# A change to a kernel

A Trainium2 kernel in raw Bass. Each change is traced through the code before it is run; then its result is given, and at the end why.

## The inputs

From the reference program:

~~~python
D_MODEL = 1024
BATCH = 1
SEQ = 256
DEPTH = 2
N_EVEN = (DEPTH + 1) // 2
N_ODD = DEPTH // 2
EPS = 1e-6
GRID_W = 64
MEM_LEN = 256
MEM_HEADS = 4
MEM_HEAD_DIM = 64
MEM_WIDTH = MEM_HEADS * MEM_HEAD_DIM
NA_HEADS = 12
NA_HEAD_DIM = 64
NA_WIDTH = NA_HEADS * NA_HEAD_DIM
NA_WIN_ROWS = 8
NA_WIN_COLS = 16
NA_QBLOCK = 16
NA_BAND = 32
GLA_HEADS = 4
GLA_DK = 96
GLA_DV = 192
GLA_KW = GLA_HEADS * GLA_DK
GLA_VW = GLA_HEADS * GLA_DV
GLA_GATE_RANK = 16
GLA_GATE_NORM = 16.0
GLA_CHUNK = 64
D_FF = 2816
N_EXPERTS = 8
TOP_K = 2
D_FF_EXPERT = 3584
MOE_BLOCK = 256
MIX_WIDTH = NA_WIDTH + MEM_WIDTH
EVEN_IN = 3 * NA_WIDTH + MEM_WIDTH
ODD_IN = 2 * GLA_KW + 2 * GLA_VW + 2 * GLA_GATE_RANK + MEM_WIDTH
kernel_name = "hybrid_natten_gla_moe_encoder"
_drawn_inputs = setup_inputs
def setup_inputs(seed: int = 0) -> dict:
    key = jax.random.key(seed)
    ks = iter(jax.random.split(key, 32))
    D = D_MODEL
    def nrm(shape, scale):
        return scale * jax.random.normal(next(ks), shape, jnp.float32)
    def gain(shape):
        return 1.0 + nrm(shape, 0.02)
    return {
        "x": nrm((BATCH, SEQ, D), 1.0),
        "mem": nrm((BATCH, MEM_LEN, D), 1.0),
        "even_norm1": gain((N_EVEN, D)),
        "even_w_in": nrm((N_EVEN, D, EVEN_IN), D ** -0.5),
        "even_rpb": nrm((N_EVEN, NA_HEADS, 2 * NA_WIN_ROWS - 1, 2 * NA_WIN_COLS - 1), 0.2),
        "even_w_out": nrm((N_EVEN, MIX_WIDTH, D), MIX_WIDTH ** -0.5),
        "even_norm2": gain((N_EVEN, D)),
        "even_w_gate": nrm((N_EVEN, D, D_FF), D ** -0.5),
        "even_w_up": nrm((N_EVEN, D, D_FF), D ** -0.5),
        "even_w_down": nrm((N_EVEN, D_FF, D), D_FF ** -0.5),
        "odd_norm1": gain((N_ODD, D)),
        "odd_w_in": nrm((N_ODD, D, ODD_IN), D ** -0.5),
        "odd_w_gk_fwd": nrm((N_ODD, GLA_GATE_RANK, GLA_KW), GLA_GATE_RANK ** -0.5),
        "odd_b_gk_fwd": nrm((N_ODD, GLA_KW), 0.1),
        "odd_w_gk_bwd": nrm((N_ODD, GLA_GATE_RANK, GLA_KW), GLA_GATE_RANK ** -0.5),
        "odd_b_gk_bwd": nrm((N_ODD, GLA_KW), 0.1),
        "odd_g_norm": gain((N_ODD, GLA_DV)),
        "odd_w_out": nrm((N_ODD, MIX_WIDTH, D), MIX_WIDTH ** -0.5),
        "odd_norm2": gain((N_ODD, D)),
        "odd_w_router": nrm((N_ODD, D, N_EXPERTS), D ** -0.5),
        "odd_w_gate": nrm((N_ODD, N_EXPERTS, D, D_FF_EXPERT), D ** -0.5),
        "odd_w_up": nrm((N_ODD, N_EXPERTS, D, D_FF_EXPERT), D ** -0.5),
        "odd_w_down": nrm((N_ODD, N_EXPERTS, D_FF_EXPERT, D), D_FF_EXPERT ** -0.5),
        "mem_norm": gain((D,)),
        "w_mem_kv": nrm((D, 2 * MEM_WIDTH), D ** -0.5),
        "final_norm": gain((D,)),
    }
def setup_inputs(seed=0):
    import zlib
    import numpy as np
    out = dict(_drawn_inputs(seed))
    spreads = {}
    factors = {'even_norm1': 2.964,
     'odd_b_gk_fwd': 17.678,
     'mem_norm': 8.0,
     'final_norm': 21.973,
     'even_norm2': 5.982,
     'odd_w_gk_fwd': 7.024,
     'odd_w_gk_bwd': 8.0,
     'odd_b_gk_bwd': 8.0,
     'odd_g_norm': 59.508,
     'odd_norm2': 8.0,
     'odd_norm1': 2.762}
    for name, (base, spread) in spreads.items():
        noise = np.random.default_rng([zlib.crc32(name.encode()), seed]).standard_normal(out[name].shape)
        drawn = base * np.exp(spread * noise) if base else spread * noise
        out[name] = __import__('jax').numpy.asarray(drawn.astype(out[name].dtype))
    for name, factor in factors.items():
        out[name] = (out[name] * factor).astype(out[name].dtype)
    return out
~~~

## The kernel

This version passes the check below. Parts that the changes do not touch are left out, as marked.

~~~python
from contextlib import ExitStack
import concourse.bass as bass
from concourse import mybir
ALU = mybir.AluOpType
ACT = mybir.ActivationFunctionType
F32 = mybir.dt.float32
F32R = mybir.dt.float32r
I32 = mybir.dt.int32
U32 = mybir.dt.uint32
AX_X = mybir.AxisListType.X
P = 128
D = 1024
T = 256
TT = T // P
KD = D // P
# ... lines 16 to 34 left out
CUT = 3
# ... lines 36 to 62 left out
BY_TOKEN = [(t, n) for t in range(TT) for n in range(2)]
BY_HALF = [(t, n) for n in range(2) for t in range(TT)]
BIAS_A, BIAS_B, BIAS_GROUPS = 4, 6, -(-GRID_W // 7)
def moe_pieces(j):
# ... lines 67 to 74 left out
    (a, i, _), (b, k, _) = found
# ... lines 76 to 124 left out
def build(nc, col, tables, shifts, x, mem, gains, rpb, gate_aug, g_norm, router, mem_kv, even_in, even_out,
          even_gate, even_up, even_down, odd_in, odd_out, exp_gate, exp_up, exp_down, out):
    with ExitStack() as ctx:
        def sb(name, shape, dt=F32):
            return ctx.enter_context(nc.sbuf_tensor(name, shape, dt))
        def sem(name):
            return ctx.enter_context(nc.semaphore(name))
        ps = ctx.enter_context(nc.psum_tensor("ps", [P, 8, 512], F32))
# ... lines 133 to 137 left out
        xt_both = sb("xt_both", [P, KD, 2 * T], F32R)
        xt_hi, xt_lo = xt_both[:, :, 0:T], xt_both[:, :, T:2 * T]
# ... lines 140 to 148 left out
        gain_of = sb("gain_of", [P, 5 * KD])
# ... lines 150 to 162 left out
        rt_gained = sb("rt_gained", [P, KD, E])
# ... lines 164 to 169 left out
        rt_sb = states[:].rearrange("p d k n -> p (d k n)")[:, 0:KD * E].rearrange("p (k e) -> p k e", k=KD)
        with nc.sbuf_tensor("memT", [P, 2, KD, T], F32R) as memT:
# ... lines 172 to 186 left out
        take(2 * KD * T - top[0])
        mem_at = top[0]
        bias = take(NA_HEADS * NDR * GRID_W).rearrange("p (x c) -> p x c", c=GRID_W)
        gain_rows = arena[0:5 * KD, mem_at:mem_at + P]
# ... lines 191 to 227 left out
        pick = take(TT * P).rearrange("p (t s) -> p t s", t=TT)
# ... lines 229 to 234 left out
        gx_hi, gx_lo = xt_hi[:, :, 0:P], xt_lo[:, :, 0:P]
        y_rows = arena[:, r_at + D:r_at + 2 * D]
        row_pick = xt_both[:, 0:TT, P:2 * P]
        y_hi, y_lo = xt_both[:, 2:4, :], xt_both[:, 4:6, :]
        def moe_raw(j):
            flat = {"raw": raw[:].rearrange("p r n -> p (r n)"),
                    "arena": arena[:, ARENA - ARENA_PLACES * HALF:ARENA],
                    "states": states[:].rearrange("p d k n -> p (d k n)")}
            at, pieces = 0, []
            for where, i, halves in moe_pieces(j):
                pieces.append((at, flat[where][:, HALF * i:HALF * (i + halves)]))
                at += HALF * halves
            return pieces
        def cum_ps(d):
            return ps[0:DK, 6 - 2 * d:8 - 2 * d, :].rearrange("p b (n c) -> p (b n) c", c=CH)
        def mixed(pair, p):
            return pair[0][:, p, :] if p < 4 else pair[1][:, (p - 4) // 2, T * (p % 2):T * (p % 2 + 1)]
        def turn_ps(i, b):
            return ps[:, b + 2 if i == 2 else b, :]
        def out0_ps(c, t):
            return ps[:, (0, 1, 6, 7)[2 * c + t], :]
        def o_ps(i, t):
            return ps[:, 6 + i % 2, DV * t:DV * (t + 1)]
        def turned_ps(bank, tokens):
            return ps[:, bank, :].rearrange("p (k t) -> p k t", k=2)[:, :, tokens]
        def out_ps(first_bank, c, t):
            return ps[:, 4 + (first_bank + 2 * c + t) % 4, :]
        top[0] = r_at
        def by_expert():
            return take(TT * E).rearrange("p (t e) -> p t e", t=TT)
        h_turned = arena[:, 0:KD * T].rearrange("p (k t) -> p k t", k=KD)
        r_logit, r_cand, r_rest, r_mask, r_past, r_place = (by_expert() for _ in range(6))
        r_one = take(2 * TT * E).rearrange("p (j t e) -> p j t e", j=2, t=TT)
        r_one1, r_one2 = r_one[:, 0], r_one[:, 1]
        r_prods = take(2 * TT * E).rearrange("p (j t e) -> p j t e", j=2, t=TT)
        r_slot = take(2 * TT).rearrange("p (j t) -> p j t", j=2)
        r_m1, r_m2, r_idx, r_gap, r_gap_exp, r_w1 = (take(TT) for _ in range(6))
        r_over, r_number, r_shift = take(E), take(E), take(E)
# ... lines 273 to 279 left out
        landed = [sem(f"landed_{r}") for r in range(RAW)]
        moe_land = [sem(f"moe_land_{q}") for q in range(MOE_SEMS)]
        hi_ready, lo_ready, slot_done = sem("hi_ready"), sem("lo_ready"), sem("slot_done")
        tables_in, rpb_in, mem_in, x_in, gain_in, gains_in, early_in = (
            sem("tables_in"), sem("rpb_in"), sem("mem_in"), sem("x_in"), sem("gain_in"), sem("gains_in"), sem("early_in"))
        gnorm_in, router_in, gate_w_in, stored = (
            sem("gnorm_in"), sem("router_in"), sem("gate_w_in"), sem("stored"))
        half_ready, zT_ones, at_zeroed = sem("half_ready"), sem("zT_ones"), sem("at_zeroed")
        sumsq_ready, eps_added, rstd_ready, gains_turned, gains_ready = (
            sem("sumsq_ready"), sem("eps_added"), sem("rstd_ready"), sem("gains_turned"), sem("gains_ready"))
        xn_ready = [sem(f"xn_ready_{t}") for t in range(TT)]
        turned, xt_hi_ready, xt_lo_ready = sem("turned"), sem("xt_hi_ready"), sem("xt_lo_ready")
        kv_copied_a, kv_copied_v = sem("kv_copied_a"), sem("kv_copied_v")
        rp_zeroed, rp_parts, bias_mm, bias_ready = sem("rp_zeroed"), sem("rp_parts"), sem("bias_mm"), sem("bias_ready")
        in0_copied_a, in0_copied_v = sem("in0_copied_a"), sem("in0_copied_v")
        scores_done, scores_max, probs_exp, probs_ready, probs_turned, probsT_ready, heads_done = (
            sem("scores_done"), sem("scores_max"), sem("probs_exp"), sem("probs_ready"),
            sem("probs_turned"), sem("probsT_ready"), sem("heads_done"))
        root_spread, root_kept, ff_scaled = sem("root_spread"), sem("root_kept"), sem("ff_scaled")
        mix_hi, mix_lo, out_bank, out_added = sem("mix_hi"), sem("mix_lo"), sem("out_bank"), sem("out_added")
        ff_rest, ff_sum, ff_silu, ff_hid, ff_hi, ff_lo, ff_bank, ff_added = (
            sem("ff_rest"), sem("ff_sum"), sem("ff_silu"), sem("ff_hid"), sem("ff_hi"), sem("ff_lo"), sem("ff_bank"), sem("ff_added"))
        in1_copied_a, in1_copied_v = sem("in1_copied_a"), sem("in1_copied_v")
        root1_spread, root1_kept, rstd2_ready, qm1_ready = (
            sem("root1_spread"), sem("root1_kept"), sem("rstd2_ready"), sem("qm1_ready"))
        gk_zeroed, zT_ready, gate_done, gate_abs, gate_exp, gate_ln, gate_ready = (
            sem("gk_zeroed"), sem("zT_ready"), sem("gate_done"), sem("gate_abs"), sem("gate_exp"),
            sem("gate_ln"), sem("gate_ready"))
        cum_done, blast_ready, decay_ready, exps_done, diff_ready, qk_ready = (
            sem("cum_done"), sem("blast_ready"), sem("decay_ready"),
# ... lines 310 to 315 stand in the diff
        sgn_ready, o_turned = sem("sgn_ready"), sem("o_turned")
        rt_ready, h_turns, h_copied_a, h_copied_v = (
            sem("rt_ready"), sem("h_turns"), sem("h_copied_a"), sem("h_copied_v"))
        dve_own = sem("dve_own")
        logits_done, gap_ready, gap_exp, masks_ready, ranks_done, units_ready = (
            sem("logits_done"), sem("gap_ready"), sem("gap_exp"), sem("masks_ready"),
            sem("ranks_done"), sem("units_ready"))
        silu_ready, hid_ready, hid_turned, hT_hi_ready, hT_lo_ready = (
            sem("silu_ready"), sem("hid_ready"), sem("hid_turned"), sem("hT_hi_ready"), sem("hT_lo_ready"))
        pick_ready, gathered, gx_hi_ready, gx_lo_ready = (
            sem("pick_ready"), sem("gathered"), sem("gx_hi_ready"), sem("gx_lo_ready"))
        slots_cleared, row_ids_in, slots_ready, slots_kept, slots_in = (
            sem("slots_cleared"), sem("row_ids_in"), sem("slots_ready"), sem("slots_kept"), sem("slots_in"))
        y_half, y_ready, slot_known, h_kept, pool_turn2 = (
            sem("y_half"), sem("y_ready"), sem("slot_known"), sem("h_kept"), sem("pool_turn2"))
        pool_turn, rows_kept, rows_known, rows_in = (
            sem("pool_turn"), sem("rows_kept"), sem("rows_known"), sem("rows_in"))
        y_hi_ready, y_lo_ready, y_spread, h_summed = (
            sem("y_hi_ready"), sem("y_lo_ready"), sem("y_spread"), sem("h_summed"))
        h_back = [sem(f"h_back_{t}") for t in range(TT)]
# ... lines 336 to 338 left out
        def _(sp):
            def put(n, src):
                if n >= RAW:
                    sp.wait_ge(lo_ready, n - RAW + 1)
                k, width = src.shape[1], src.shape[2]
                sp.dma_start(raw[:, n % RAW, 0:k * width].rearrange("p (k n) -> p k n", k=k),
                             src).then_inc(landed[n % RAW], 16)
# ... lines 346 to 392 left out
            def expert_loads(base, e, count=UNIT_SLOTS, first_unit=False):
                wg, wu, wd = (w[bass.ds(e, 1)].rearrange("e (k p) f -> p (e k) f", p=P)
                              for w in (exp_gate, exp_up, exp_down))
                src = {}
                for c in range(NC):
                    for half in range(2):
                        cols = slice(FC * c, FC * (c + 1))
                        src[moe_slot("gate", c, half)] = wg[:, 4 * half:4 * half + 4, cols]
                        src[moe_slot("up", c, half)] = wu[:, 4 * half:4 * half + 4, cols]
                        src[moe_slot("down", c, half)] = wd[:, 4 * c + 2 * half:4 * c + 2 * half + 2, :]
                for j in range(count):
# ... lines 404 to 410 left out
                    pieces = moe_raw(j)
                    k = src[j].shape[1] // len(pieces)
                    for i, (_, dst) in enumerate(pieces):
                        sp.dma_start(dst.rearrange("p (k n) -> p k n", k=k),
                                     src[j][:, k * i:k * (i + 1), :]).then_inc(moe_land[j % MOE_SEMS], 16)
# ... lines 416 to 437 left out
        def _(act):
            cut = [0]
            def high_to(last):
                while cut[0] <= last:
# ... lines 442 to 449 left out
                    act.activation(w_hi[:, n % CUT, 0:w], raw[:, n % RAW, 0:w], ACT.Copy).then_inc(hi_ready, 1)
# ... lines 451 to 454 left out
            def mean_squares(i, src, pieces):
                for t, n in pieces:
                    cols = slice(512 * n, 512 * (n + 1))
                    act.activation(xn[:, t, cols], src[:, t, cols], ACT.Square, scale=float(D) ** -0.5,
                                   accum_out=ss[:, TT * i + t, n:n + 1]).then_inc(sumsq_ready, 1)
            def turned_high(i):
                for b in range(4):
                    act.wait_ge(turned, 4 * i + b + 1)
                    for k in (2 * b, 2 * b + 1):
                        ins = act.activation((memT_hi if i == 0 else xt_hi)[:, k, :],
                                             turn_ps(i, b)[:, T * (k % 2):T * (k % 2 + 1)], ACT.Copy,
                                             scale=gain_of[:, KD * i + k:KD * i + k + 1])
                    ins.then_inc(xt_hi_ready, 1)
            def norm(i, src, tokens):
                for t in tokens:
                    k = TT * i + t
                    act.wait_ge(rstd_ready, k + 1)
                    for n in range(2):
                        cols = slice(512 * n, 512 * (n + 1))
                        act.activation(xn[:, t, cols], src[:, t, cols], ACT.Copy,
                                       scale=rstd[:, k:k + 1]).then_inc(xn_ready[t], 1)
            def exps(m):
                for a in range(2):
# ... lines 478 to 481 left out
                    for t in range(TT):
                        src = ps[:, 2 + a, T * t:T * (t + 1)] if PAIRS0[m] >= 6 else s_a[:, a, t, :]
                        act.activation(s_a[:, a, t, :], src, ACT.Exp, bias=stat[:, n, t, 0:1],
                                       accum_out=stat[:, n, t, 1:2]).then_inc(probs_exp, 1)
            def probs_high(m, a):
# ... lines 487 to 490 left out
                act.activation(pT_a[:, a].rearrange("p j q -> p (j q)"), ps[:, 4, :], ACT.Copy).then_inc(probsT_ready, 1)
            def mixed_high(m):
                act.wait_ge(heads_done, 2 * m + 2)
                act.activation(mixed((xt_hi, hT_hi), PAIRS0[m]), ps[:, 5, 0:T], ACT.Copy).then_inc(mix_hi, 1)
            act.wait_ge(mem_in, 16)
            mean_squares(0, mem_sb, BY_TOKEN)
# ... lines 497 to 500 left out
            mean_squares(1, h, BY_TOKEN)
# ... lines 502 to 506 left out
            for b in range(2):
                act.activation(mkT[:, b, :], ps[:, 4 + b, 0:T], ACT.Copy).then_inc(kv_copied_a, 1)
            def in0_copy(b):
                act.wait_ge(slot_done, S_IN0 + 2 * b + 2)
                c = IN0_BLOCKS[b]
                src = ps[:, 0, :]
                if c < 3:
                    dst, src = qkT[:, 4 * c:4 * c + 2, :], src.rearrange("p (i t) -> p i t", i=2)
                elif c == 3:
                    dst = v0[:, 0, 0:512]
                else:
                    dst, src = v0[:, :, 512:768], src.rearrange("p (t n) -> p t n", t=TT)
                act.activation(dst, src, ACT.Copy, scale=float(HEAD) ** -0.5 if c < 2 else 1.0).then_inc(in0_copied_a, 1)
# ... lines 520 to 551 left out
            def second_part(dst, bank):
                act.activation(dst.rearrange("p (j t) -> p j t", j=2), ps[:, bank:bank + 2, T:2 * T],
                               ACT.Copy).then_inc(ff_rest, 1)
            for c in range(FF_N):
# ... lines 556 to 561 left out
                if c == 0:
                    act.wait_ge(root_spread, 1)
                    act.activation(root_row, ps[:, 4, 0:T], ACT.Copy).then_inc(root_kept, 1)
# ... lines 565 to 573 left out
                act.activation(hT_hi[:, c % 2, :], hid[:, c % 2, :], ACT.Copy).then_inc(ff_hi, 1)
                high_to(ff_slot("up", c) + CUT)
            high_to(S_IN1 - 2 + CUT)
            for q, piece in enumerate(BY_TOKEN):
# ... lines 578 to 586 left out
            act.activation(root1_row, ps[:, 6, 0:T], ACT.Copy).then_inc(root1_kept, 1)
            products(I_Q + 1)
            act.activation(qg[0:DK, 0:2, :], pair_of(qg, 0), ACT.Copy, scale=float(DK) ** -0.5).then_inc(in1_copied_a, 1)
# ... lines 590 to 592 left out
            for i in range(4):
                g = glog[:, i // 2, i % 2, :]
                act.wait_ge(gate_abs, i + 1)
                act.activation(g, g, ACT.Exp, scale=-1.0).then_inc(gate_exp, 1)
# ... lines 597 to 601 left out
            act.activation(kg[0:DK, 0:2, :], pair_of(kg, 2), ACT.Copy).then_inc(in1_copied_a, 1)
# ... lines 603 to 605 left out
            for d in range(2):
                for dst, sign in ((qe, 1.0), (ke, -1.0)):
                    act.activation(dst[0:DK, d].rearrange("p (n c) -> p n c", c=CH), cum_ps(d), ACT.Exp,
                                   scale=sign).then_inc(exps_done, 1)
                act.activation(decay[0:DK, d], blast[0:DK, d], ACT.Exp).then_inc(decay_ready, 1)
            def gates_silu(c):
                products(I_G + 2 * c + 1)
                for t in range(TT):
                    ins = act.activation(sg[:, t, 384 * c:384 * (c + 1)], ps[:, 2 * c + t, 0:384], ACT.Silu,
                                         scale=rstd[:, 3 * TT + t:3 * TT + t + 1])
                ins.then_inc(in1_copied_a, 1)
            gates_silu(0)
            for d in range(2):
                act.wait_ge(kd_turned, 2 * d + 2)
                act.activation(kdt[:, d], ps[:, 4 + 2 * d:6 + 2 * d, 0:KW], ACT.Copy).then_inc(kdt_ready, 1)
# ... lines 621 to 629 left out
            def mem1_probs(p):
                for i in (16 + 2 * p, 17 + 2 * p):
# ... lines 632 to 634 left out
                    act.activation(pT_b[:, i % 2].rearrange("p j q -> p (j q)"), ps[:, 6 + i % 2, :],
                                   ACT.Copy).then_inc(probsT_ready, 1)
            def mem1_high(p):
                act.wait_ge(heads_done, 18 + 2 * p)
                act.activation(hT_hi[:, 0, T * p:T * (p + 1)], ps[:, 3, 0:T], ACT.Copy).then_inc(mix_hi, 1)
# ... lines 640 to 647 left out
            act.activation(v1[:, 0, 0:384], ps[:, 0, 0:384], ACT.Copy, scale=rstd2[:, 0:1]).then_inc(in1_copied_a, 1)
# ... lines 649 to 653 left out
            act.activation(v1[:, 0, 384:768], ps[:, 2, 0:384], ACT.Copy, scale=rstd2[:, 0:1]).then_inc(in1_copied_a, 1)
            mem1_high(1)
            high_to(I_V + 3 + CUT)
            def heads_high(b):
                act.wait_ge(o_turned, b + 1)
                act.activation(xt_hi[:, 2 * b:2 * b + 2, :],
                               ps[:, b, :].rearrange("p (k t) -> p k t", k=2), ACT.Copy).then_inc(mix_hi, 1)
            for i in range(GH):
# ... lines 662 to 664 left out
                for t in range(TT):
# ... lines 666 to 668 left out
                    act.activation(junk[:, k % 2, :], o_ps(i, t), ACT.Square, scale=rstd[:, 3 * TT + t:3 * TT + t + 1],
# ... lines 670 to 672 left out
            def h_copy(turns, dst, src):
                act.wait_ge(h_turns, turns)
                act.activation(dst, src, ACT.Copy).then_inc(h_copied_a, 1)
# ... lines 676 to 680 left out
            high_to(S_OUT1 + 2 + CUT)
            act.wait_ge(out_added, 4 + 3)
            mean_squares(4, h, [(0, 1)])
            for t in range(TT):
                cols = slice(P * t, P * (t + 1))
                h_copy(2 + t, h_turned[:, 4:6, cols], turned_ps(2, cols))
            act.wait_ge(out_added, 4 + 4)
            mean_squares(4, h, [(1, 1)])
            high_to(S_MOE - 1 + CUT)
            act.wait_ge(gap_ready, 1)
            act.activation(r_gap_exp, r_gap, ACT.Exp).then_inc(gap_exp, 1)
            def gather_high(v, b):
                act.wait_ge(gathered, v * 2 + (b + 1))
# ... lines 694 to 705 stand in the diff
                    j, n = done[0], S_MOE + done[0]
                    so_far, per_unit = moe_landed(j)
                    act.wait_ge(moe_land[j % MOE_SEMS],
                                u * per_unit + (so_far + (per_unit if j >= UNIT_SLOTS else 0)))
                    act.wait_ge(slot_done, u * UNIT_SLOTS + (n - CUT + 1))
                    for at, src in moe_raw(j):
                        ins = act.activation(w_hi[:, n % CUT, at:at + src.shape[1]], src, ACT.Copy)
                    ins.then_inc(hi_ready, 1)
                    done[0] += 1
            def first_block(u, done, j0):
                high_unit(u, done, j0 + moe_slot("gate", 0, 1) + CUT)
                act.wait_ge(slot_done, u * UNIT_SLOTS + (S_MOE + j0 + moe_slot("gate", 0, 1) + 1))
                act.activation(silu_sb[:, 0, :], ps[:, 0, :], ACT.Silu).then_inc(silu_ready, 1)
            def rest_of_unit(u, last):
                done = [moe_slot("gate", 0, 1) + CUT + 1]
                end = UNIT_SLOTS - 1 if last else UNIT_SLOTS - 1 + CUT
                def hT_high(i):
# ... lines 723 to 725 left out
                    act.activation(hT_hi[:, i % 2, :], ps[:, 4, :], ACT.Copy).then_inc(hT_hi_ready, 1)
# ... lines 727 to 742 left out
                for n in range(2):
# ... lines 744 to 748 left out
                    if last:
                        act.activation(y_hi[:, n, :], ps[:, 5 + n, :], ACT.Copy,
                                       scale=slot_wt[:, 0:1]).then_inc(y_hi_ready, 1)
                    else:
                        act.activation(y_rows[:, 512 * n:512 * (n + 1)], ps[:, 5 + n, :], ACT.Copy,
                                       scale=slot_wt[:, 0:1]).then_inc(y_ready, 1)
# ... lines 755 to 767 left out
            for n in range(2):
                cols = slice(512 * n, 512 * (n + 1))
                act.activation(xn[:, 0, cols], xn[:, 0, cols], ACT.Copy,
                               scale=rstd[:, 5 * TT:5 * TT + 1]).then_inc(xn_ready[0], 1)
        @block.gpsimd
        def _(pool):
# ... lines 774 to 794 left out
            for i in range(GH):
                pool.wait_ge(o_squared, TT * (i + 1))
                k = slice(TT * i, TT * (i + 1))
                pool.tensor_scalar(gss[:, 1, k], gss[:, 0, k], 1.0 / DV, EPS, ALU.mult, ALU.add).then_inc(o_ms, 1)
# ... lines 799 to 834 left out
        def _(dve):
# ... lines 836 to 842 left out
            def low_to(last):
                while cut[0] <= last:
# ... lines 845 to 847 left out
                    dve.tensor_tensor(w_lo[:, n % CUT, 0:w], raw[:, n % RAW, 0:w],
                                      w_hi[:, n % CUT, 0:w].bitcast(F32), ALU.subtract).then_inc(lo_ready, 1)
                    cut[0] += 1
            def products(n):
                low_to(n + CUT)
                dve.wait_ge(slot_done, n + 1)
            def add_eps(i, pieces, tokens=range(TT)):
                for t in tokens:
                    k = TT * i + t
                    dve.wait_ge(sumsq_ready, 4 * i + pieces.index((t, 1)) + 1)
                    dve.tensor_scalar(ss[:, k, 0:1], ss[:, k, 0:1], ss[:, k, 1:2], EPS, ALU.add,
                                      ALU.add).then_inc(eps_added, 1)
            def norm(i, src, tokens):
                for t in tokens:
                    k = TT * i + t
                    dve.wait_ge(rstd_ready, k + 1)
                    for n in range(2):
# ... lines 865 to 873 stand in the diff
                    dve.scalar_tensor_tensor(xn[:, t, cols], src[:, t, cols], rstd[:, k:k + 1], gain[:, cols],
                                             ALU.mult, ALU.mult).then_inc(xn_ready[t], 1)
            def turned_low(i):
                for b in range(4):
                    dve.wait_ge(xt_hi_ready, 4 * i + b + 1)
                    hi, lo = (memT_hi, memT_lo) if i == 0 else (xt_hi, xt_lo)
                    for k in (2 * b, 2 * b + 1):
                        ins = dve.scalar_tensor_tensor(lo[:, k, :], turn_ps(i, b)[:, T * (k % 2):T * (k % 2 + 1)],
                                                       gain_of[:, KD * i + k:KD * i + k + 1], hi[:, k, :].bitcast(F32),
                                                       ALU.mult, ALU.subtract)
                    ins.then_inc(xt_lo_ready, 1)
            def scores_shifted(m):
                for a in range(2):
# ... lines 887 to 900 left out
            def probs_scaled(m):
                for a in range(2):
# ... lines 903 to 906 left out
                    for t in range(TT):
                        dve.tensor_scalar(s_a[:, a, t, :], s_a[:, a, t, :], stat[:, n, t, 2:3], None,
                                          ALU.mult).then_inc(probs_ready, 1)
            def mixed_low(m):
                dve.wait_ge(mix_hi, m + 1)
                p = PAIRS0[m]
                dve.tensor_tensor(mixed((xt_lo, hT_lo), p), ps[:, 5, 0:T], mixed((xt_hi, hT_hi), p).bitcast(F32),
                                  ALU.subtract).then_inc(mix_lo, 1)
# ... lines 915 to 921 left out
            def h_copy(turns, dst, src):
                dve.wait_ge(h_turns, turns)
                dve.tensor_copy(dst, src).then_inc(h_copied_v, 1)
# ... lines 925 to 934 left out
            dve.tensor_copy(gain_of[:], ps[:, 7, 0:5 * KD]).then_inc(gains_ready, 1)
            add_eps(0, BY_TOKEN)
# ... lines 937 to 940 left out
            add_eps(1, BY_TOKEN)
# ... lines 942 to 950 left out
            for q in (64, 96):
                r0 = DR0 - q // 32 % 2
                dve.wait_ge(rp_parts, q // 32 + 1)
                dve.tensor_tensor(rp_cut[q:q + 32], rp_a[q:q + 32, :, r0:r0 + NDR], rp_cut[q:q + 32].bitcast(F32),
                                  ALU.subtract).then_inc(rp_parts, 1)
# ... lines 956 to 958 left out
            def in0_copy(b):
                dve.wait_ge(slot_done, S_IN0 + 2 * b + 2)
                c = IN0_BLOCKS[b]
                src = ps[:, 1, :].rearrange("p (i t) -> p i t", i=2)
                if c in (0, 4):
                    i0 = 2 if c == 0 else 12
                    dve.tensor_scalar(qkT[:, i0:i0 + 2, :], src, float(HEAD) ** -0.5, None, ALU.mult
# ... lines 966 to 968 left out
                else:
                    dve.tensor_copy(qkT[:, 4 * c + 2:4 * c + 4, :], src).then_inc(in0_copied_v, 1)
# ... lines 971 to 994 left out
            dve.tensor_tensor(rt_gained[:], rt_sb[:], gain_of[:, 4 * KD:5 * KD].unsqueeze(2).broadcast_to([P, KD, E]),
                              ALU.mult).then_inc(rt_ready, 1)
# ... lines 997 to 1020 left out
            for c in range(FF_N):
# ... lines 1022 to 1029 left out
                dve.tensor_tensor(gate, gate, root_row.unsqueeze(1).broadcast_to([P, 2, T]),
                                  ALU.mult).then_inc(ff_scaled, 1)
# ... lines 1032 to 1036 left out
                dve.tensor_tensor(hid[:, c % 2, :], silu_sb[:, c % 2, :], hid[:, c % 2, :],
                                  ALU.mult).then_inc(ff_hid, 1)
                dve.wait_ge(ff_hi, c + 1)
                dve.tensor_tensor(hT_lo[:, c % 2, :], hid[:, c % 2, :], hT_hi[:, c % 2, :].bitcast(F32),
                                  ALU.subtract).then_inc(ff_lo, 1)
            low_to(S_IN1 - 2 + CUT)
            for q, (t, n) in enumerate(BY_TOKEN):
# ... lines 1044 to 1049 left out
                dve.scalar_tensor_tensor(hs, ps[:, 4 + 2 * t + n, :], rstd[:, k:k + 1], hs, ALU.mult, ALU.add
                                         ).then_inc(ff_added, 1)
            turned_low(3)
            add_eps(3, BY_TOKEN)
# ... lines 1054 to 1056 left out
            dve.tensor_tensor(zT[0:2 * RANK], ps[0:2 * RANK, 4, 0:T], root1_row[0:2 * RANK], ALU.mult).then_inc(zT_ready, 1)
            dve.scalar_tensor_tensor(qm1, ps[:, 5, :].rearrange("p (i t) -> p i t", i=2), float(HEAD) ** -0.5,
                                     root1_row.unsqueeze(1).broadcast_to([P, 2, T]), ALU.mult, ALU.mult
                                     ).then_inc(qm1_ready, 1)
            dve.wait_ge(rstd_ready, 4 * TT)
            dve.tensor_tensor(rstd2[:], rstd[:, 3 * TT:4 * TT], rstd[:, 3 * TT:4 * TT], ALU.mult).then_inc(rstd2_ready, 1)
            products(I_Q + 1)
            dve.tensor_scalar(qg[0:DK, 2:4, :], ps[0:DK, 1, :].rearrange("p (h t) -> p h t", h=2), float(DK) ** -0.5,
                              None, ALU.mult).then_inc(in1_copied_v, 1)
            for i in range(4):
                g = glog[:, i // 2, i % 2, :]
                dve.wait_ge(gate_ln, i + 1)
                dve.scalar_tensor_tensor(g, ps[:, 4 + i, 0:KW], 0.0, g, ALU.min, ALU.subtract
# ... lines 1070 to 1072 left out
            for d in range(2):
# ... lines 1074 to 1076 left out
                dve.tensor_tensor(bt[0:DK, d].rearrange("p (n c) -> p n c", c=CH),
                                  blast[0:DK, d].unsqueeze(2).broadcast_to([DK, GH * NCH, CH]), cum_ps(d),
                                  ALU.subtract).then_inc(diff_ready, 1)
            dve.wait_ge(in1_copied_a, 2)
            for d in range(2):
                dve.wait_ge(kd_exp, d + 1)
                dve.tensor_tensor(bt[0:DK, d], bt[0:DK, d], kg[0:DK].rearrange("p h t -> p (h t)"),
                                  ALU.mult).then_inc(kd_ready, 1)
            for d in range(2):
                for x, (dst, src) in enumerate(((qe, qg), (ke, kg))):
                    dve.wait_ge(exps_done, 2 * d + x + 1)
                    dve.tensor_tensor(dst[0:DK, d], dst[0:DK, d], src[0:DK].rearrange("p h t -> p (h t)"),
                                      ALU.mult).then_inc(qk_ready, 1)
# ... lines 1090 to 1094 left out
            def mem1_norm(p):
                for i in (16 + 2 * p, 17 + 2 * p):
# ... lines 1097 to 1099 left out
                    for t in range(TT):
                        dve.tensor_scalar(s_b[:, i % 3, t, :], s_b[:, i % 3, t, :], stat[:, i, t, 2:3], None,
                                          ALU.mult).then_inc(probs_ready, 1)
            def mem1_low(p):
                dve.wait_ge(mix_hi, 9 + p)
                dve.tensor_tensor(hT_lo[:, 0, T * p:T * (p + 1)], ps[:, 3, 0:T],
                                  hT_hi[:, 0, T * p:T * (p + 1)].bitcast(F32), ALU.subtract).then_inc(mix_lo, 1)
# ... lines 1107 to 1113 left out
            for t in range(TT):
                sg4 = sg[:, t, :].rearrange("p (h n) -> p h n", n=DV)
                ins = dve.scalar_tensor_tensor(sg4, sg4, rstd[:, 3 * TT + t:3 * TT + t + 1],
                                               gnb.unsqueeze(1).broadcast_to([P, GH, DV]), ALU.mult, ALU.mult)
# ... lines 1118 to 1123 left out
            dve.tensor_scalar(v1[:, 1, 0:384], ps[:, 1, 0:384], rstd2[:, 1:2], None, ALU.mult).then_inc(in1_copied_v, 1)
# ... lines 1125 to 1128 left out
            dve.tensor_scalar(v1[:, 1, 384:768], ps[:, 0, 0:384], rstd2[:, 1:2], None, ALU.mult).then_inc(in1_copied_v, 1)
            mem1_low(1)
            def o_norm(i):
                c = slice(DV * i, DV * (i + 1))
                dve.wait_ge(o_rstd, i + 1)
                for t in range(TT):
                    dve.scalar_tensor_tensor(o1[:, t, c], o_ps(i, t), gss[:, 2, TT * i + t:TT * i + t + 1],
                                             sg[:, t, c], ALU.mult, ALU.mult).then_inc(o_ready, 1)
# ... lines 1137 to 1140 left out
            for i in range(GH):
# ... lines 1142 to 1147 left out
                for k in (1, 2):
                    settle()
                    for d in range(2):
                        n = k if d == 0 else 3 - k
                        f = decay[0:DK, d, NCH * i + n:NCH * i + n + 1]
                        ins = dve.scalar_tensor_tensor(st[0:DK, d, k, :], st[0:DK, d, k - 1, :], f,
                                                       STATE_PS(d, k), ALU.mult, ALU.add)
# ... lines 1155 to 1173 left out
            for b in range(3):
# ... lines 1175 to 1177 left out
                dve.tensor_tensor(xt_lo[:, 2 * b:2 * b + 2, :], ps[:, b, :].rearrange("p (k t) -> p k t", k=2),
                                  xt_hi[:, 2 * b:2 * b + 2, :].bitcast(F32), ALU.subtract).then_inc(mix_lo, 1)
# ... lines 1180 to 1196 left out
            def first_of_largest(src, m, cand, idx, onehot):
                mark(dve.tensor_reduce(m, src, AX_X, ALU.max))
                settle()
                mark(dve.tensor_tensor(cand, src, over_e(m), ALU.is_equal))
                settle()
                mark(dve.scalar_tensor_tensor(cand, cand, -100.0, over_t(i8), ALU.mult, ALU.add))
# ... lines 1203 to 1211 left out
            mark(dve.scalar_tensor_tensor(r_rest, r_one1, NEG, r_logit, ALU.mult, ALU.add))
# ... lines 1213 to 1215 left out
            mark(dve.tensor_tensor(r_gap, r_m2, r_m1, ALU.subtract))
            settle()
            dve.wait_ge(rstd_ready, 5 * TT)
            dve.tensor_tensor(r_gap, r_gap, rstd[:, 4 * TT:5 * TT], ALU.mult).then_inc(gap_ready, 1)
# ... lines 1220 to 1225 left out
            dve.tensor_tensor(slot_pair[:, 1, :, 1], r_gap_exp, slot_pair[:, 0, :, 1], ALU.mult).then_inc(slots_ready, 1)
            dve.wait_ge(ranks_done, 1)
            dve.wait_ge(masks_ready, 1)
            mark(dve.scalar_tensor_tensor(r_cand, ps[:, 1, 0:TT * E].rearrange("p (t e) -> p t e", t=TT), 1.0,
                                          r_mask, ALU.add, ALU.mult))
# ... lines 1231 to 1233 left out
            for t in range(TT):
                k = 4 * TT + t
                dve.tensor_scalar(pick[:, t, :], iota, u_slot[:, t, 0:1], rstd[:, k:k + 1], ALU.is_equal, ALU.mult
                                  ).then_inc(pick_ready, 1)
            def gather_low(v, b):
                dve.wait_ge(gx_hi_ready, v * 2 + (b + 1))
                dve.tensor_tensor(gx_lo[:, 4 * b:4 * b + 4, :],
                                  ps[:, 2 + b, :].rearrange("p (k t) -> p k t", k=4),
                                  gx_hi[:, 4 * b:4 * b + 4, :].bitcast(F32), ALU.subtract
                                  ).then_inc(gx_lo_ready, 1)
            dve.wait_ge(ranks_done, 2)
            mark(dve.tensor_scalar(r_over, ps[:, 0, 0:E], float(P), None, ALU.is_gt))
            settle()
            mark(dve.tensor_tensor_scan(r_number, const("ones")[:, 0:E], r_over, 0.0, ALU.mult, ALU.add))
            settle()
            for j in range(3):
                mark(dve.scalar_tensor_tensor(r_sel[:, j, :], r_number, float(j + 1), r_over,
                                              ALU.is_equal, ALU.mult))
            settle()
            mark(dve.tensor_tensor(r_prod, r_sel, i8.unsqueeze(1).broadcast_to([P, 3, E]), ALU.mult))
            mark(dve.tensor_copy(unit_f[:, 0:1], r_number[:, E - 1:E]))
            settle()
# ... lines 1256 to 1269 stand in the diff
                    dve.wait_ge(hi_ready, u * UNIT_SLOTS + (n + 1))
                    for at, src in moe_raw(done[0]):
                        cols = slice(at, at + src.shape[1])
                        ins = dve.tensor_tensor(w_lo[:, n % CUT, cols], src,
                                                w_hi[:, n % CUT, cols].bitcast(F32), ALU.subtract)
                    ins.then_inc(lo_ready, 1)
                    done[0] += 1
            def hidden_product(u, j0, c):
                dve.wait_ge(slot_done, u * UNIT_SLOTS + (S_MOE + j0 + moe_slot("up", c, 1) + 1))
# ... lines 1279 to 1287 stand in the diff
            settle()
            mark(dve.tensor_scalar(r_shift, r_shift, float(E - 2), float(P), ALU.add, ALU.mult))
            settle()
            mark(dve.tensor_tensor(r_past, r_past, over_t(r_shift), ALU.mult))
            settle()
            mark(dve.tensor_tensor(r_place, r_place, r_past, ALU.add))
            settle()
            mark(dve.tensor_tensor(r_prods, r_one, r_place.unsqueeze(1).broadcast_to([P, 2, TT, E]), ALU.mult))
            settle()
            mark(dve.tensor_reduce(r_slot, r_prods, AX_X, ALU.add))
            settle()
            dve.tensor_copy(slot_of[:], r_slot).then_inc(slots_ready, 1)
            dve.memset(ss[:, TT * 5:TT * 6, :], 0.0).then_inc(y_ready, 1)
            up_end = moe_slot("up", 0, 1) + CUT
            low_unit(0, begun, up_end)
# ... lines 1303 to 1305 left out
            def rest_of_unit(u, last):
                done = [up_end + 1]
                end = UNIT_SLOTS - 1 if last else UNIT_SLOTS - 1 + CUT
                def hT_low(i):
                    dve.wait_ge(hT_hi_ready, u * NC + (i + 1))
                    dve.tensor_tensor(hT_lo[:, i % 2, :], ps[:, 4, :], hT_hi[:, i % 2, :].bitcast(F32),
                                      ALU.subtract).then_inc(hT_lo_ready, 1)
                for c in range(1, NC):
                    low_unit(u, done, min(moe_slot("gate", c, 1) + CUT, end))
                    hT_low(c - 1)
                    if c < NC - 1:
                        low_unit(u, done, moe_slot("up", c, 1) + CUT)
# ... lines 1318 to 1337 left out
                low_unit(u, done, UNIT_SLOTS - 2)
                hT_low(NC - 1)
                if last:
                    low_unit(u, done, end)
                else:
                    gather_low(u + 1, 0)
                    low_unit(u, done, UNIT_SLOTS - 1)
                    gather_low(u + 1, 1)
                    low_unit(u, done, end)
                    low_unit(u, done, UNIT_SLOTS + up_end)
# ... lines 1348 to 1351 left out
            for n in range(2):
                dve.wait_ge(y_hi_ready, n + 1)
                dve.scalar_tensor_tensor(y_lo[:, n, :], ps[:, 5 + n, :], slot_wt[:, 0:1], y_hi[:, n, :].bitcast(F32),
                                         ALU.mult, ALU.subtract).then_inc(y_lo_ready, 1)
# ... lines 1356 to 1362 left out
            for t in range(TT):
                cols = slice(512 * t, 512 * (t + 1))
                add_eps(5, BY_HALF, range(t, t + 1))
                dve.tensor_tensor(xn[:, 0, cols], h[:, 0, cols], gain[:, cols], ALU.mult).then_inc(xn_ready[0], 1)
            dve.wait_ge(rstd_ready, 5 * TT + 2)
            for n in range(2):
                cols = slice(512 * n, 512 * (n + 1))
                dve.scalar_tensor_tensor(xn[:, 1, cols], h[:, 1, cols], rstd[:, 5 * TT + 1:5 * TT + 2], gain[:, cols],
                                         ALU.mult, ALU.mult).then_inc(xn_ready[1], 1)
        @block.tensor
        def _(pe):
# ... lines 1374 to 1382 left out
            xt = (xt_hi, xt_lo)
            hT = (hT_hi, hT_lo)
            def turn(i):
                norms = i if i < 2 else i - 1
                for t in range(TT):
                    for k in range(KD):
# ... lines 1389 to 1398 left out
            def project(n0, groups, fresh=None, bank_done=None, halves=range(2), before_last=None, second=(),
                        left=tokens_of, last_in=0):
                for half in halves:
# ... lines 1402 to 1406 left out
                    for g, (dst, form, tok, cols) in enumerate(groups):
                        if before_last is not None and half == last_in and g == len(groups) - 1:
                            before_last()
                        for k4 in range(4):
# ... lines 1411 to 1415 left out
                            ins = mul3(dst, a, b, k == 0 and g not in second, k == KD - 1, shared=bool(second))
# ... lines 1417 to 1477 left out
            pe.transpose(ps[:, 7, 0:5 * KD], gain_rows, ident[0:5 * KD, 0:5 * KD]).then_inc(gains_turned, 1)
# ... lines 1479 to 1599 left out
            for c in range(FF_N + 1):
                if c < FF_N:
                    for kind in ("gate", "up"):
                        n = ff_slot(kind, c)
                        w = slot(n, KD)
# ... lines 1605 to 1607 left out
                        for j in range(2):
                            for k in range(KD):
# ... lines 1610 to 1613 left out
                                pe.matmul(dst, whi, xt_both[:, k], start=(k == 0), stop=False,
                                          skip_group_check=True)
                                ins = pe.matmul(dst[:, T:2 * T], wlo, xt_hi[:, k], start=False, stop=(k == KD - 1),
# ... lines 1617 to 1620 left out
                if c >= 1:
# ... lines 1622 to 1628 left out
                    for t in range(TT):
                        for half in range(2):
# ... lines 1631 to 1635 left out
                            if i == FF_N - 1 and (t, half) != BY_TOKEN[-1]:
                                ins.then_inc(ff_bank, 1)
                    ins.then_inc(slot_done, 1)
            for t in range(TT):
                for k in range(KD):
# ... lines 1641 to 1811 left out
            def router_products(t, ks, copied):
                pe.wait_ge(h_copied_a, copied)
                pe.wait_ge(h_copied_v, copied)
                for k in ks:
                    ins = pe.matmul(ps[:, t, 0:E], h_turned[:, k, tok[t]], rt_gained[:, k, :],
                                    start=(k == 0), stop=(k == KD - 1))
                return ins
            def first_of_router():
                pe.wait_ge(rt_ready, 1)
                for t in range(TT):
                    router_products(t, range(0, 4), 1)
                turn_h(0, range(4, 8), 4 + 3).then_inc(h_turns, 1)
            project_out(0, range(2), fresh=[(mix_lo, 12), (mix_lo, 13)], before_last=lambda: turn_heads(2))
            project_out(1, range(1))
            turn_h(0, range(0, 4), 4 + 1)
            turn_h(1, range(0, 4), 4 + 2).then_inc(h_turns, 1)
            project_out(1, range(1, 2), before_last=first_of_router, last_in=1)
# ... lines 1829 to 1848 stand in the diff
            pe.wait_ge(units_ready, 1)
            n_more = pe.value_load(unit_i[0:1, 0:1], min_val=0, max_val=3)
            gx = (gx_hi, gx_lo)
            def unit(u, last):
                def cut_slot(j, k):
                    pe.wait_ge(lo_ready, u * UNIT_SLOTS + (S_MOE + j + 1))
                    return [a[:, (S_MOE + j) % CUT, :].rearrange("p (k n) -> p k n", k=k) for a in (w_hi, w_lo)]
                def hidden(kind, c):
                    for half in range(2):
                        if kind == "gate" and c == 0:
                            pe.wait_ge(gx_lo_ready, u * 2 + (half + 1))
                        w = cut_slot(moe_slot(kind, c, half), 4)
                        for k4 in range(4):
                            k = 4 * half + k4
                            ins = mul3(ps[:, 2 * (c % 2) + (kind == "up"), :], part(gx, k), part(w, k4),
                                       k == 0, k == KD - 1)
# ... lines 1865 to 1960 left out
~~~

## The check

Each version is built for the chip and then run in the instruction-level simulator with its race detector on. The run must end, and the outputs must be finite and agree with the reference within bounds. A version can fail by a data race, a semaphore race, a deadlock, NaN or inf, wrong values, a read of memory that it has not written, or a refusal by the build. The simulator fills memory that was never written with NaN and refuses most reads of bytes that still belong to an earlier tile. The race detector takes semaphore waits and drains, with what follows from them, as order. Queue order serves between TensorE's matmuls and transposes, except in the row-tile case below; on another engine it does not order a compute instruction's write after an earlier compute instruction's read, whatever the distance. It also counts as data races, when nothing orders them, two engines on one PSUM bank and 32-partition quadrant, reads included; two matmuls from different row tiles of one tiling mode into one bank and quadrant; and two Pool instructions in which different Q7 cores both read or both write the same 16 partitions, the cores being counted from each operand's start partition. A wait on an engine's compute instruction covers its earlier compute instructions. Most reads of SBUF or PSUM bytes last written under another tensor's name are refused, padding included.

## Change 1, to the kernel above

~~~diff
--- before.py
+++ after.py
@@ -310,6 +310,7 @@
             sem("exps_done"), sem("diff_ready"), sem("qk_ready"))
         kd_exp, kd_ready, kd_turned, kdt_ready = (
             sem("kd_exp"), sem("kd_ready"), sem("kd_turned"), sem("kdt_ready"))
+        first_gathered, first_hi = sem("first_gathered"), sem("first_hi")
         state_done, states_ready, at_done, at_ready, o_done, o_squared, o_ms, o_rstd, o_ready = (
             sem("state_done"), sem("states_ready"), sem("at_done"), sem("at_ready"), sem("o_done"),
             sem("o_squared"), sem("o_ms"), sem("o_rstd"), sem("o_ready"))
@@ -694,12 +695,16 @@
                 act.activation(gx_hi[:, 4 * b:4 * b + 4, :],
                                ps[:, 2 + b, :].rearrange("p (k t) -> p k t", k=4),
                                ACT.Copy).then_inc(gx_hi_ready, 1)
+            def gained_high(k):
+                return act.activation(gx_hi[:, k, :], ps[:, 2 + k // 4, P * (k % 4):P * (k % 4 + 1)], ACT.Copy,
+                                      scale=gain_of[:, 4 * KD + k:4 * KD + k + 1])
             for b in range(2):
+                act.wait_ge(first_gathered, b + 1)
+                gained_high(4 * b)
+                gained_high(4 * b + 1).then_inc(first_hi, 1)
                 act.wait_ge(gathered, b + 1)
-                for k in range(4 * b, 4 * b + 4):
-                    ins = act.activation(gx_hi[:, k, :], ps[:, 2 + b, P * (k % 4):P * (k % 4 + 1)], ACT.Copy,
-                                         scale=gain_of[:, 4 * KD + k:4 * KD + k + 1])
-                ins.then_inc(gx_hi_ready, 1)
+                gained_high(4 * b + 2)
+                gained_high(4 * b + 3).then_inc(gx_hi_ready, 1)
             act.wait_ge(units_ready, 1)
             def high_unit(u, done, last):
                 while done[0] <= last:
@@ -865,9 +870,9 @@
                         cols = slice(512 * n, 512 * (n + 1))
                         dve.tensor_scalar(xn[:, t, cols], src[:, t, cols], rstd[:, k:k + 1], None, ALU.mult
                                           ).then_inc(xn_ready[t], 1)
-            def norm_gained(i, src):
+            def norm_gained(i, src, pieces):
                 dve.wait_ge(gain_in, 16 * (i - 3))
-                for t, n in BY_TOKEN:
+                for t, n in pieces:
                     cols = slice(512 * n, 512 * (n + 1))
                     k = TT * i + t
                     dve.wait_ge(rstd_ready, k + 1)
@@ -1256,14 +1261,18 @@
             mark(dve.tensor_reduce(unit_f[:, 1:4], r_prod, AX_X, ALU.add))
             settle()
             dve.tensor_copy(unit_i[:], unit_f).then_inc(units_ready, 1)
+            def gained_low(k):
+                return dve.scalar_tensor_tensor(gx_lo[:, k, :], ps[:, 2 + k // 4, P * (k % 4):P * (k % 4 + 1)],
+                                                gain_of[:, 4 * KD + k:4 * KD + k + 1], gx_hi[:, k, :].bitcast(F32),
+                                                ALU.mult, ALU.subtract)
+            for b in range(2):
+                dve.wait_ge(first_hi, b + 1)
+                gained_low(4 * b)
+                gained_low(4 * b + 1)
+                dve.wait_ge(gx_hi_ready, b + 1)
+                gained_low(4 * b + 2)
+                gained_low(4 * b + 3).then_inc(gx_lo_ready, 1)
             low_to(S_MOE - 1 + CUT)
-            for b in range(2):
-                dve.wait_ge(gx_hi_ready, b + 1)
-                for k in range(4 * b, 4 * b + 4):
-                    ins = dve.scalar_tensor_tensor(gx_lo[:, k, :], ps[:, 2 + b, P * (k % 4):P * (k % 4 + 1)],
-                                                   gain_of[:, 4 * KD + k:4 * KD + k + 1], gx_hi[:, k, :].bitcast(F32),
-                                                   ALU.mult, ALU.subtract)
-                ins.then_inc(gx_lo_ready, 1)
             def low_unit(u, done, last):
                 while done[0] <= last:
                     n = S_MOE + done[0]
@@ -1279,9 +1288,14 @@
                 dve.wait_ge(silu_ready, u * NC + ((NC if j0 else 0) + c + 1))
                 dve.tensor_tensor(hid[:, c % 2, :], silu_sb[:, c % 2, :], ps[:, 2 * (c % 2) + 1, :],
                                   ALU.mult).then_inc(hid_ready, 1)
-            norm_gained(4, h)
             begun = [CUT]
+            low_unit(0, begun, CUT)
+            norm_gained(4, h, BY_TOKEN[:2])
             low_unit(0, begun, 1 + CUT)
+            norm_gained(4, h, BY_TOKEN[2:3])
+            low_unit(0, begun, 2 + CUT)
+            norm_gained(4, h, BY_TOKEN[3:])
+            low_unit(0, begun, 3 + CUT)
             mark(dve.tensor_tensor(r_shift, r_number, i8, ALU.subtract))
             mark(dve.tensor_scalar(r_past, u_slot, float(P) - 0.5, None, ALU.is_gt))
             mark(dve.scalar_tensor_tensor(r_place, over_t(i8), float(P), u_slot, ALU.mult, ALU.add))
@@ -1829,20 +1843,25 @@
             router_products(0, range(4, 8), 2)
             turn_h(1, range(4, 8), 4 + 4).then_inc(h_turns, 1)
             router_products(1, range(4, 8), 3).then_inc(logits_done, 1)
-            for _ in range(9):
-                pe.matmul(ps[:, 4, :], xt_hi[:, 0, 0:P], xt_both[:, 0, :], start=True, stop=True)
+            def unread_products(count):
+                for _ in range(count):
+                    pe.matmul(ps[:, 4, :], xt_hi[:, 0, 0:P], xt_both[:, 0, :], start=True, stop=True)
+            unread_products(12)
             pe.wait_ge(masks_ready, 1)
             before, ones = const("before"), const("ones")
             pe.matmul(ps[:, 1, 0:E], before, r_mask[:, 0, :], start=True, stop=True)
             for dst, second in ((ps[:, 1, E:2 * E], before), (ps[:, 0, 0:E], ones)):
                 pe.matmul(dst, ones, r_mask[:, 0, :], start=True, stop=False)
                 pe.matmul(dst, second, r_mask[:, 1, :], start=False, stop=True).then_inc(ranks_done, 1)
+            unread_products(4)
             def gather(b):
                 pe.wait_ge(pick_ready, 2)
                 for k in range(4 * b, 4 * b + 4):
                     for t in range(TT):
                         ins = pe.matmul(ps[:, 2 + b, P * (k % 4):P * (k % 4 + 1)], h[:, t, P * k:P * (k + 1)],
                                         pick[:, t, :], start=(t == 0), stop=(t == 1))
+                    if k % 4 == 1:
+                        ins.then_inc(first_gathered, 1)
                 ins.then_inc(gathered, 1)
             for b in range(2):
                 gather(b)
~~~

### Trace

1. The hunks in order.
 - Semaphores: `first_gathered` and `first_hi` are added.
 - ScalarE: the first unit's gather copy is split. Columns k = 4b, 4b+1 of bank 2+b follow `first_gathered`; k = 4b+2, 4b+3 follow `gathered`. The target is `gx_hi`.
 - VectorE `norm_gained`: it takes a list of pieces.
 - VectorE: the `gx_lo` block moves ahead of `low_to(S_MOE - 1 + CUT)` and is split by `first_hi` and `gx_hi_ready`.
 - VectorE: `norm_gained` is interleaved with `low_unit` calls up to 3 + CUT.
 - TensorE: nine unread products on bank 4 become 12 + 4, and `gather` increments `first_gathered` when `k % 4 == 1`.

2. Semaphore counts. In `gather(0)`, k runs 0..3, and `k % 4 == 1` holds at k = 1 only. `ins` is then the t = 1 matmul of k = 1, which takes `first_gathered` to 1. At k = 3, `gathered` becomes 1. `gather(1)` runs k = 4..7 and increments at k = 5 and k = 7. ScalarE waits for 1 and then 2, and gives `first_hi` 1 and 2 and `gx_hi_ready` 1 and 2. Each wait is met by exactly one increment, made by one engine in order. No semaphore race appears here.

3. Operands and indexing. For k = 5, `ps[:, 2 + k // 4, P * (k % 4):P * (k % 4 + 1)]` is bank 3, columns 128..255. That is where `gather(1)` writes k = 5: `ps[:, 2 + b, P * (k % 4):...]` with b = 1. For k = 2 it is bank 2, columns 256..383. The scale `gain_of[:, 34:35]` for k = 2 is the old expression. The values and column ranges therefore match the old loop, and ScalarE and VectorE may both read PSUM.

4. Does ScalarE read bank 2 while TensorE still writes it? The TensorE queue for b = 0 is:
 - k = 0, t = 0, 1 into columns 0..127;
 - k = 1, t = 0, 1 into columns 128..255, with `first_gathered` to 1 on the last;
 - k = 2, t = 0, 1 into columns 256..383;
 - k = 3, t = 0, 1 into columns 384..511, with `gathered` to 1 on the last.
 ScalarE does `act.wait_ge(first_gathered, b + 1)` and then `gained_high(0)`, reading columns 0..127 of bank 2 on all 128 partitions. That wait covers the k = 0 and k = 1 matmuls. Nothing makes the k = 2 and k = 3 matmuls wait for that read: between the two increments the TensorE stream has only `pe.matmul` calls, and its sole wait, `pe.wait_ge(pick_ready, 2)`, stands at the start of `gather`. Nor does ScalarE wait for k = 3 until `act.wait_ge(gathered, b + 1)`, after the first two copies. So the four later matmuls and the two copies are unordered, in bank 2 and in every quadrant.

5. Do disjoint columns excuse it? The Trainium skill's PSUM page says engines must be kept apart by bank and 32-partition quadrant, not by address: a TensorE write against a ScalarE read in one bank and quadrant raises the collision error, disjoint columns included. The check counts the same. The matmul output covers all 128 partitions (the `pick` token slots are moving columns, and the stationary `h[:, t, P * k:P * (k + 1)]` gives 128 output partitions), so every quadrant is shared. The old code had ScalarE wait for `gathered`, after the bank's last matmul, so this overlap is new.

6. Bank 3 repeats it: after `first_gathered` reaches 2, ScalarE reads columns 0..255 of bank 3 while k = 6 and 7 write columns 256..511.

7. VectorE against ScalarE. VectorE waits for `first_hi` at 1 and reads bank 2 in `gained_low(0)` and `gained_low(1)`. ScalarE, after incrementing `first_hi`, waits only for `gathered` at 1 and reads bank 2 in `gained_high(2)` and `gained_high(3)`. Neither waits for the other, and reads against reads on one bank and quadrant count. VectorE can also read bank 2 while the k = 2 and 3 matmuls write, since `first_hi` follows only from the k = 1 matmul. Formerly VectorE waited for `gx_hi_ready`, which came after all four ScalarE copies of that bank. This is a second, independent conflict.

8. Unread products. They write bank 4 and read `xt_hi` and `xt_both`, as the nine did; the four new ones follow the ranks matmuls. Do they meet the `gx_hi` write in the same storage? `gx_hi` is `xt_hi[:, :, 0:P]`, which the products read as `xt_hi[:, 0, 0:P]`. ScalarE writes it only after `first_gathered`, whose matmul is behind them on TensorE, and a wait on an engine's compute instruction covers its earlier compute instructions. This closes. Bank 4's next use is in a left-out part.

9. The interleaving in VectorE. `begun` starts at 3, and `low_unit` to CUT, 1 + CUT, 2 + CUT and 3 + CUT takes j = 3, 4, 5, 6. For j = 6, `hi_ready` needs ScalarE to have passed `slot_done` of S_MOE + 4, that is, four slots done by TensorE. If the slots run gate, gate, up, up, those need lows 0..3, which VectorE finishes before, and `gx_lo`, which now comes earlier; no cycle shows. The slot order is in left-out lines. The pieces `BY_TOKEN[:2]`, `[2:3]` and `[3:]` cover all four pairs once, writing `xn`. The repeated `gain_in` wait at 16 is harmless.

10. Forecast. No value, count or hang fault appears. The first conflict met is bank 2: ScalarE's copies of k = 0 and 1 against the matmuls of k = 2 and 3, unordered on every schedule. The VectorE and ScalarE reads of one bank come after. A data race on a PSUM bank is expected.

Verdict before the run: it fails with a data race (chance of passing: 3 in 100).

### Result

The version failed with a data race.

~~~text
PsumBankConflict: PSUM bank conflict (core 0): Activation READ(ps) and the earlier PE WRITE(ps) both use PSUM bank 2, partitions 0-31, and nothing orders them: the earlier instruction is PE instruction #2682 and engine Activation is only synchronized with PE instructions through #2678.
Prior Instruction I-7178 :  PE Matmult out=[dt.float32@ps_set+1408:[[4096, 128], [1, 128]]] in=[dt.float32@arena_set+2176:[[13464, 128], [1, 128]], dt.float32@h_set+1408:[[2048, 128], [1, 128]]] start_tensor_calc=False stop_tensor_calc=True tile_size=(128, 128) tile_position=(0, 0)  update:S[gathered]++1
Current Instruction I-2017 : ACT Activation wait:S[first_gathered]>=1 out=[dt.float32r@xt_both_set:[[4096, 128], [1, 128]]] in=[dt.float32@ps_set+1024:[[4096, 128], [1, 128]], 0, dt.float32@gain_of_set+32:[[40, 128], [1, 1]], 0] func=ActivationFunctionType.Copy 
~~~

## Trying a fix

Steps 4 and 5 found this fault. The Activation waiting on `first_gathered` >= 1 reads bank 2 at offset 1024 (k = 0). The later matmul at 1408, PE #2682, writes k = 3 and raises `gathered`; order reaches only #2678. Steps 6 and 7 name the siblings, so each pair needs its own bank.

~~~diff
--- before.py
+++ after.py
@@ -258,4 +258,6 @@
         def turned_ps(bank, tokens):
             return ps[:, bank, :].rearrange("p (k t) -> p k t", k=2)[:, :, tokens]
+        def gathered_ps(k):
+            return ps[:, (2, 5, 3, 6)[k // 2], P * (k % 2):P * (k % 2 + 1)]
         def out_ps(first_bank, c, t):
             return ps[:, 4 + (first_bank + 2 * c + t) % 4, :]
@@ -697,5 +699,5 @@
                                ACT.Copy).then_inc(gx_hi_ready, 1)
             def gained_high(k):
-                return act.activation(gx_hi[:, k, :], ps[:, 2 + k // 4, P * (k % 4):P * (k % 4 + 1)], ACT.Copy,
+                return act.activation(gx_hi[:, k, :], gathered_ps(k), ACT.Copy,
                                       scale=gain_of[:, 4 * KD + k:4 * KD + k + 1])
             for b in range(2):
@@ -1263,5 +1265,5 @@
             dve.tensor_copy(unit_i[:], unit_f).then_inc(units_ready, 1)
             def gained_low(k):
-                return dve.scalar_tensor_tensor(gx_lo[:, k, :], ps[:, 2 + k // 4, P * (k % 4):P * (k % 4 + 1)],
+                return dve.scalar_tensor_tensor(gx_lo[:, k, :], gathered_ps(k),
                                                 gain_of[:, 4 * KD + k:4 * KD + k + 1], gx_hi[:, k, :].bitcast(F32),
                                                 ALU.mult, ALU.subtract)
@@ -1859,5 +1861,5 @@
                 for k in range(4 * b, 4 * b + 4):
                     for t in range(TT):
-                        ins = pe.matmul(ps[:, 2 + b, P * (k % 4):P * (k % 4 + 1)], h[:, t, P * k:P * (k + 1)],
+                        ins = pe.matmul(gathered_ps(k), h[:, t, P * k:P * (k + 1)],
                                         pick[:, t, :], start=(t == 0), stop=(t == 1))
                     if k % 4 == 1:
~~~

The pairs use banks 2, 5, 3 and 6. Each bank's matmuls end before ScalarE's signal, and VectorE reads only banks that ScalarE has finished. Output projection used banks 5 and 6 earlier; VectorE's adds stand likely before `pick_ready`. The printed down-product results return there after `gx_lo_ready`. Semaphore counts stay as they were. The main risks are a left-out use of bank 5 or 6, and a second fault in the moved `low_unit` calls. Chance of passing: 85 in 100.

The patched version passed the check.

The pass confirms that the simulator finds no bank conflict, wrong value or deadlock with the pairs in banks 2, 5, 3 and 6; the patched version was not run on a chip. The patch cures the fault and keeps the early copies, giving up no overlap; it occupies two more banks during the gather. That VectorE's adds precede `pick_ready`, and that no left-out line uses bank 5 or 6 during the gather, were guesses at left-out lines; for these the run is the only evidence.

## Why change 1 failed

The deciding rule comes from the check and from the Trainium skill's page on PSUM: engines must be ordered per bank and 32-partition quadrant, whatever the columns. Before the change, ScalarE's wait for `gathered` stood behind the bank's last matmul, and VectorE's wait for `gx_hi_ready` behind its last copy. That page reports hardware errors and wrong reads for such overlaps, so on a chip the failing version would be exposed to both when the accesses coincide (not run).

The trace in hindsight. The forecast was right. Step 4 decided it, with step 5 supplying the bank-and-quadrant rule. Step 10 says "unordered on every schedule", which fits a detector that reports missing order. Step 7's second conflict, VectorE's reads beside ScalarE's reads and the later matmuls in one bank, was not reached by the failing run; the patched version does not have it, as each pair has its own bank. Step 6's bank 3 case is likewise gone. Step 9 rested on the left-out slot order; the patched version keeps that interleaving and passed, so its doubt is settled for the simulator. Step 8's left-out use of bank 4 also gave no failure in the patched version.

To carry over. When a consumer is released part-way through a producer's run of matmuls, check each remaining matmul against the read: it must write a different PSUM bank, or only other 32-partition quadrants of that bank, or be ordered with the read by waits. Disjoint columns of one bank and quadrant do not separate the engines. The same holds between two engines that both read.
